# A change to a kernel

A Trainium2 kernel in raw Bass. Each change is traced through the code before it is run; then its result is given, and at the end why.

## The inputs

From the reference program:

~~~python
D_MODEL = 1024
BATCH = 1
SEQ = 512
DEPTH = 2
DEC_BATCH = 8
DEC_SEQ = 4
PAST_LEN = 2048
PAGE_SIZE = 128
N_HEADS = 8
N_KV_HEADS = 2
HEAD_DIM = D_MODEL // N_HEADS
KV_GROUP = N_HEADS // N_KV_HEADS
ROT_DIM = HEAD_DIM // 4
IDX_HEADS = 8
IDX_DIM = 64
IDX_ROT = IDX_DIM // 4
TOPK_MAX = 256
CONV_CH = D_MODEL
CONV_W = 3
D_FF = 4 * D_MODEL
N_META = 16
ROPE_THETA = 500000.0
QBLK = 128
LN_EPS = 1e-5
ALPHA = (2 * DEPTH) ** 0.25
BETA = (8 * DEPTH) ** -0.25
Q_W = N_HEADS * HEAD_DIM
KV_W = N_KV_HEADS * HEAD_DIM
IQ_W = IDX_HEADS * IDX_DIM
SPLITS = (Q_W, KV_W, KV_W, IQ_W, IDX_DIM, IDX_HEADS, CONV_CH, CONV_CH, CONV_CH, D_MODEL, D_MODEL)
P_TOTAL = Q_W + 2 * KV_W + IQ_W + IDX_DIM + IDX_HEADS + 3 * CONV_CH + 2 * D_MODEL
kernel_name = 'dsa_shortconv_gated_hybrid_step'
_drawn_inputs = setup_inputs
def setup_inputs(seed: int = 0) -> dict:
    key = jax.random.key(seed)
    ks = jax.random.split(key, 24)
    n_pages = PAST_LEN // PAGE_SIZE
    n_pool = (DEC_BATCH * n_pages * 5) // 4
    f32 = jnp.float32
    nrm = lambda k, s: jax.random.normal(k, s, f32)
    perm = jax.random.permutation(ks[0], n_pool)[:DEC_BATCH * n_pages]
    return {
        'x_prompt': nrm(ks[1], (BATCH, SEQ, D_MODEL)),
        'x_sample': nrm(ks[2], (DEC_BATCH, DEC_SEQ, D_MODEL)),
        'cache_k': nrm(ks[3], (DEPTH, n_pool, PAGE_SIZE, N_KV_HEADS, HEAD_DIM)),
        'cache_v': nrm(ks[4], (DEPTH, n_pool, PAGE_SIZE, N_KV_HEADS, HEAD_DIM)),
        'cache_idx_k': nrm(ks[5], (DEPTH, n_pool, PAGE_SIZE, IDX_DIM)),
        'state_conv': nrm(ks[6], (DEPTH, DEC_BATCH, CONV_W - 1, CONV_CH)),
        'page_table': perm.reshape(DEC_BATCH, n_pages).astype(jnp.int32),
        'meta_tokens': nrm(ks[7], (N_META, D_MODEL)),
        'w_in': nrm(ks[8], (DEPTH, D_MODEL, P_TOTAL)) * D_MODEL ** -0.5,
        'conv_w': nrm(ks[9], (DEPTH, CONV_W, CONV_CH)) * CONV_W ** -0.5,
        'w_attn_out': nrm(ks[10], (DEPTH, Q_W, D_MODEL)) * Q_W ** -0.5,
        'w_conv_out': nrm(ks[11], (DEPTH, CONV_CH, D_MODEL)) * CONV_CH ** -0.5,
        'w_o': nrm(ks[12], (DEPTH, D_MODEL, D_MODEL)) * (D_MODEL ** -0.5 * BETA),
        'ln1_g': 1.0 + 0.02 * nrm(ks[13], (DEPTH, D_MODEL)),
        'ln1_b': 0.02 * nrm(ks[14], (DEPTH, D_MODEL)),
        'w_up': nrm(ks[15], (DEPTH, D_MODEL, D_FF)) * D_MODEL ** -0.5,
        'w_down': nrm(ks[16], (DEPTH, D_FF, D_MODEL)) * (D_FF ** -0.5 * BETA),
        'ln2_g': 1.0 + 0.02 * nrm(ks[17], (DEPTH, D_MODEL)),
        'ln2_b': 0.02 * nrm(ks[18], (DEPTH, D_MODEL)),
    }
def setup_inputs(seed=0):
    import zlib
    import numpy as np
    out = dict(_drawn_inputs(seed))
    spreads = {}
    factors = {}
    for name, (base, spread) in spreads.items():
        noise = np.random.default_rng([zlib.crc32(name.encode()), seed]).standard_normal(out[name].shape)
        drawn = base * np.exp(spread * noise) if base else spread * noise
        out[name] = __import__('jax').numpy.asarray(drawn.astype(out[name].dtype))
    for name, factor in factors.items():
        out[name] = (out[name] * factor).astype(out[name].dtype)
    return out
~~~

## The kernel

This version passes the check below. Parts that the changes do not touch are left out, as marked.

~~~python
from contextlib import ExitStack, contextmanager
import concourse.bass as bass
from concourse import mybir
F32 = mybir.dt.float32
F32R = mybir.dt.float32r
BF16 = mybir.dt.bfloat16
I32 = mybir.dt.int32
U32 = mybir.dt.uint32
ACT = mybir.ActivationFunctionType
ALU = mybir.AluOpType
AX_X = mybir.AxisListType.X
P = 128
DM = 1024
KC = DM // P
DEPTH = 2
SEQ, N_META = 512, 16
RP = SEQ + N_META
NB, NS = 8, 4
RS = NB * NS
R = RP + RS
RH = R // 2
HEADS, KVH, HD = 8, 2, 128
# ... lines 23 to 27 left out
PAST, PAGE = 2048, 128
NPG = PAST // PAGE
TPP = PAST // P
KEYS_S = PAST + RS
# ... lines 32 to 48 left out
PTILES = TILES[:5]
# ... lines 50 to 53 left out
READY, HIDDEN = 56, 38
# ... lines 55 to 59 left out
def slot_use(ph):
    return 5 + 4 * ph
def gate_use(k, hh, i):
    n = 3 * hh + k
# ... lines 64 to 69 stand in the diff
PRE = (18, 3, 3)
GATE_UNITS, CONV_UNITS, LAST_FILL = 24, 8, 8
JOB_FILL = KC * (GATE_UNITS + CONV_UNITS) - sum(PRE) - LAST_FILL
SLOT_FILL = [JOB_FILL * (j + 1) // len(JOBS) - JOB_FILL * j // len(JOBS) for j in range(len(JOBS))]
# ... lines 74 to 91 left out
def apart(eng, started):
    eng.sem_inc(started, 1)
class Chain:
    def __init__(self, eng, sem, started):
        self.eng, self.sem, self.started, self.base, self.k = eng, sem, started, 0, 0
# ... lines 97 to 117 left out
def trunk_program(nc, a):
    with ExitStack() as ctx:
# ... lines 120 to 127 left out
        BIG = KC * R * 4
        X = sb("X", [P, KC, R], F32)
        off_axh, off_axl, off_ahh, off_ahl = (arena(n, BIG) for n in ("r_axh", "r_axl", "r_ahh", "r_ahl"))
        AXh, AXl = at("AXh", [P, KC, R], F32R, off_axh), at("AXl", [P, KC, R], F32R, off_axl)
        AHh, AHl = at("AHh", [P, KC, R], F32R, off_ahh), at("AHl", [P, KC, R], F32R, off_ahl)
# ... lines 133 to 160 left out
        RELU_S = [at(f"RELU_S{g}", [P, KEYS_S], F32, o) for g, o in enumerate((off_u, off_ahh))]
        UE = at("UE", [P, UE_W], F32, off_u)
        CY = at("CY", [P, R], F32, off_u + 2336)
        ICOS, ISIN = at("ICOS", [P, R], F32, off_u), at("ISIN", [P, R], F32, off_u + 2240)
        QCOS, QSIN = at("QCOS", [32, R], F32, off_u + 4480), at("QSIN", [32, R], F32, off_u + 6720)
        KI, KD = at("KI", [P, R], F32, off_u + 8960), at("KD", [P, R], F32, off_u + 11200)
        KDl = at("KDl", [P, R], F32R, off_u + 11200)
# ... lines 168 to 176 left out
        MT = [at(f"MT{i}", [P, R], F32, off_u + 2240 * i) for i in range(4)]
        NAT = [at(f"NAT{i}", [P, DM], F32, off_u + 4096 * i) for i in range(3)]
        ST = [sb(f"ST{s}", [P, KC, P], F32) for s in range(2)]
        WH = [sb(f"WH{s}", [P, KC, P], F32R) for s in range(2)]
# ... lines 181 to 184 left out
        KT = sb("KT", [P, KVH, R], F32)
        VN = sb("VN", [P, 6, KV_W], F32)
# ... lines 187 to 196 left out
        VT = at("VT", [P, KVH, R], F32, off_m)
        PALL = at("PALL", [P, P], F32, off_m + 1024)
        SCN = at("SCN", [P, P], F32, off_m + 2 * 4 * R)
        QIh = [at(f"QIh{c}", [P, RP], F32R, off_m + 8 * R + 4 * P + 4 * RP * c if c < 3 else off_u) for c in range(4)]
        SELF = at("SELF", [RS, 2, P], F32, off_m)
        SQ = at("SQ", [P, KC, RH], F32, off_m)
# ... lines 203 to 219 left out
        WIB = sb("WIB", [P, 2, RS], F32)
# ... lines 221 to 223 left out
        IDXH = sb("IDXH", [P, 4, NB], U32)
        top = sb("top", [P, 4, 8], F32)
        st = sb("st", [P, 16], F32)
        stp = sb("stp", [P, 2, 4], F32)
# ... lines 228 to 234 stand in the diff
            return PB[:, c, :] if c < 3 else PS[1][:, c - 3, :]
        def sc_bank(j):
            p, odd = j // 2, j % 2
            return 2 * odd if p >= 12 else 2 - 2 * (p % 2) + odd
        V1 = PB[:, 2:4, 0:RH]
        XT = [(0, 16)] + [(16 + P * j, P) for j in range(4)] + [(RP, RS)]
        def x_banks(t):
            return PS[t % 2] if t < 4 else PB[:, 2 * (t - 4):2 * (t - 4) + 2, :]
        def x_rows(t, hb):
            return x_banks(t)[:, hb, :].rearrange("p (c r) -> p c r", r=P)[:, :, 0:XT[t][1]]
        def sem(name):
            return ctx.enter_context(nc.semaphore(name))
# ... lines 247 to 250 left out
        half_mm, half_ea, half_ed, v1_ev = sem("half_mm"), sem("half_ea"), sem("half_ed"), sem("v1_ev")
        hid_ready = sem("hid_ready")
        evac_done = [sem(f"evac_done{s}") for s in range(2)]
        started = sem("started")
        a_ready = sem("a_ready")
# ... lines 256 to 261 stand in the diff
        qi_split = sem("qi_split")
        ki_t, ki_e, wi_mm, wib_ready = sem("ki_t"), sem("ki_e"), sem("wi_mm"), sem("wib_ready")
        kv_t, kv_e = sem("kv_t"), sem("kv_e")
        out_small = sem("out_small")
        out_k, out_v = [sem(f"out_k{i}") for i in range(2)], sem("out_v")
# ... lines 267 to 290 left out
        YT = [(16 + P * j, P) for j in range(4)] + [(RP, RS)]
        y_bank = (PS[0], PS[1], PS[0], PS[1], PB[:, 0:2, :])
# ... lines 293 to 371 left out
        def _(pool):
            def rest(s, n, slot):
                pool.wait_ge(hi_done[s], n + 1)
                pool.tensor_tensor(WL[slot][:, :, :], ST[s][:, :, :], WH[slot][:, :, :].bitcast(F32),
                                   ALU.subtract).then_inc(lo_done[s], 1)
# ... lines 377 to 382 left out
            for l in range(DEPTH):
# ... lines 384 to 413 left out
                def gather(j):
                    g, c, rows = j // 8, j % 4, (rows_k, rows_v)[j // 4 % 2]
# ... lines 416 to 463 left out
                def column_rests(ph, slots):
                    for t, slot in enumerate(slots):
                        rest(t % 2, l * USES[t % 2] + phase_use(t % 2, ph) + t // 2, slot)
# ... lines 467 to 473 left out
        def _(pe):
            for s in range(6):
                pe.sem_inc(mm_done[s], 1)
            def products(out, slot, hi, lo, k, r0, r1):
                for x, y in ((WH[slot], hi), (WL[slot], hi), (WH[slot], lo)):
                    mm = pe.matmul(out, x[:, k, :], y[:, k, r0:r1], start=(k == 0 and y is hi and x is WH[slot]),
                                   stop=(k == KC - 1 and y is lo))
                return mm
            def unit(s, u, e, hi, lo, ready=None, slot=None, out=None, after=a_ready):
                slot, out = s if slot is None else slot, PS[s] if out is None else out
                pe.wait_ge(lo_done[s], u + 2)
                if e is not None:
                    pe.wait_ge(evac_done[s], e + 1)
                for k in range(KC):
                    if ready is not None:
                        pe.wait_ge(after, ready + k)
                    mm = pair_products(out, slot, hi, lo, k)
                mm.then_inc(mm_done[slot], 1)
            def pair_products(out, slot, hi, lo, k):
                for x, y in ((WH[slot], hi), (WL[slot], hi), (WH[slot], lo)):
                    for h in range(2):
# ... lines 495 to 502 stand in the diff
                    pe.wait_ge(*ev)
# ... lines 504 to 510 stand in the diff
                    mm.then_inc(mm_done[slot], 1)
            def half_mean(q):
                pe.wait_ge(xs_ready, q + 1)
                h = q % 2
                pe.matmul(PB[:, 2 * h, 0:RH], ones[:, :], XS[:, RH * h:RH * h + RH], start=True, stop=True
                          ).then_inc(ln_sum, 1)
            def half_var(q):
                pe.wait_ge(ln_red, q + 1)
                h = q % 2
                pe.matmul(PB[:, 2 * h + 1, 0:RH], ones[:, :], SS[:, RH * h:RH * h + RH], start=True, stop=True
                          ).then_inc(ln_var, 1)
            pe.wait_ge(id_in, 16)
            for t, (c0, n) in enumerate(XT):
# ... lines 524 to 534 stand in the diff
                    return l * USES[s] + n
                x0 = l * READY + 1
                def p1_half(i):
# ... lines 538 to 545 stand in the diff
                    if l > 0 and i == 2:
                        half_var(4 * l - 1)
# ... lines 548 to 553 stand in the diff
                pe.wait_ge(half_ea, l * 24 + 10)
                unit(0, use(0, 3), l * PAIR_USES, AXh, AXl, slot=2)
                pe.wait_ge(half_ea, l * 24 + 12)
                unit(1, use(1, 3), l * PAIR_USES, AXh, AXl, slot=4)
                unit(0, use(0, 4), None, AXh, AXl, slot=5, out=PB[:, 2:4, :])
                def column_chunks(ph):
                    at_k = [0]
                    def go(n):
                        for _ in range(n):
# ... lines 563 to 567 left out
                            mm = pair_products(PS[s], s, AXh, AXl, k)
                            if k == KC - 1:
                                mm.then_inc(mm_done[s], 1)
# ... lines 571 to 576 left out
                for t, (c0, n) in enumerate(TILES):
                    tr = pe.transpose(PB[0:n, 0, 80 * t:80 * t + 72], KI[0:72, c0:c0 + n], ident[0:72, 0:72])
                tr.then_inc(ki_t, 1)
                pe.matmul(PB[:, 1, 0:RS], expand[ID:ID + IH, :], KI[ID:ID + IH, RP:R], start=True, stop=True)
# ... lines 581 to 584 left out
                for p in range(16):
                    r = 1 + p // 4
                    c0, n = PTILES[r]
# ... lines 588 to 595 left out
                    for k0 in range(0, KW[r], 512):
                        k1 = min(k0 + 512, KW[r])
                        for i, (x, y) in enumerate(((QIh[c], KDh), (QIl[:, c], KDh), (QIh[c], KDl))):
                            for odd in range(2):
                                hp = slice(ID * odd, ID * odd + ID)
                                mm = pe.matmul(PB[0:n, sc_bank(2 * p + odd) + k0 // 512, 0:k1 - k0], x[hp, c0:c0 + n],
                                               y[hp, k0:k1], start=(i == 0), stop=(i == 2))
                                if i == 2 and k1 == KW[r]:
                                    mm.then_inc(sc_mm, 1)
# ... lines 605 to 613 left out
                for t, (c0, n) in enumerate(TILES):
                    if t >= 2:
                        pe.wait_ge(kv_e, l * 6 + t - 1)
                    for h in range(KVH):
                        pe.transpose(PB[0:n, 2 + t % 2, P * h:P * h + P], KT[:, h, c0:c0 + n], ident[:, :])
                        tr = pe.transpose(PB[0:n, 2 + t % 2, 256 + P * h:256 + P * h + P], VT[:, h, c0:c0 + n],
# ... lines 620 to 632 left out
                def ik_scores(q):
# ... lines 634 to 640 left out
                    for par in range(2):
                        for j in range(4):
                            mm = pe.matmul(PB[32 * j:32 * j + 32, 2 + par, :],
                                           QS[ID * par:ID * par + ID, 4 * g + j].rearrange("p h s -> p (h s)"),
                                           KIT[j][ID * par:ID * par + ID, :], start=True, stop=True)
                    mm.then_inc(ss_step, 1)
# ... lines 647 to 652 left out
                for b in range(NB):
                    b4 = 32 * (b % 4)
                    mm = pe.matmul(PB[b4:b4 + 32, 0, 32 * (b // 4):32 * (b // 4) + 32],
                                   QS[0:ID, b].rearrange("p h s -> p (h s)"), KD[0:ID, RP:R], start=True, stop=True)
                mm.then_inc(ss_mm, 1)
# ... lines 658 to 664 left out
                for g in range(2):
                    mm = pe.matmul(PB[0:RS, 1, 0:RS], WIB[:, g, :], RELU_S[g][:, PAST:KEYS_S],
                                   start=(g == 0), stop=(g == 1))
                mm.then_inc(w_mm, 1)
# ... lines 669 to 671 left out
                def fill(n):
                    for _ in range(n):
# ... lines 674 to 680 left out
                        if u < GATE_UNITS:
                            mm = pair_products(PS[s], s, AXh, AXl, k)
                        else:
                            mm = pair_products(PS[s], s, AHh, AHl, k)
                        if k == KC - 1:
                            mm.then_inc(mm_done[s], 1)
                        fill_k[0] += 1
                def p_logits(j):
# ... lines 689 to 696 left out
                    for k0 in range(0, KW[r], 512):
# ... lines 698 to 703 left out
                        mm = pe.matmul(bank, q, KT[:, n, k0:k1], start=False, stop=True)
                    mm.then_inc(lp_mm, 1)
# ... lines 706 to 717 left out
                def p_values(j):
# ... lines 719 to 726 left out
                    for kt in range(keys(r)):
                        k1 = min(P, KW[r] - P * kt)
                        mm = pe.matmul(PB[:, 3, 0:m], VN[0:k1, kt, HD * n:HD * n + HD],
                                       PPT[j % 2][0:k1, m * kt:m * kt + m], start=(kt == 0), stop=(kt == keys(r) - 1))
                    mm.then_inc(op_mm, 1)
# ... lines 732 to 770 left out
                def gb_products(n):
                    for _ in range(n):
# ... lines 773 to 780 left out
                        mm = pair_products(PS[0], s, AXh, AXl, k)
                        if k == KC - 1:
                            mm.then_inc(mm_done[s], 1)
# ... lines 784 to 799 left out
                for g in range(2):
# ... lines 801 to 815 left out
                    def logits(q):
# ... lines 817 to 821 left out
                        for b4 in range(4):
                            mm = pe.matmul(PB[32 * b4:32 * b4 + 32, c, :],
                                           QP[:, 4 * g + b4, n].rearrange("p h s -> p (h s)"), KTX[4 * (q % 2) + b4][:, :],
                                           start=(n == 0), stop=False)
                        mm.then_inc(kt_mm, 1)
# ... lines 827 to 856 left out
                    def values(c):
# ... lines 858 to 862 left out
                        for j in range(w):
                            for b4 in range(4):
# ... lines 865 to 868 left out
                                mm = pe.matmul(out_s[32 * b4:32 * b4 + 32, :], pt, vv,
                                               start=(c == 0 and j == 0), stop=(c == 4))
                        mm.then_inc(pv_mm, 1)
# ... lines 872 to 893 left out
                for h in range(2):
                    for k in range(KC):
# ... lines 896 to 899 left out
                        mm = products(PS[0][:, h, 0:RH], 0, AXh, AXl, k, RH * h, RH * h + RH)
                mm.then_inc(mm_done[0], 1)
# ... lines 902 to 912 left out
                def up_halves(i0, i1):
                    for i in range(i0, i1):
                        t = i % 6
                        half_unit(i, t % 2, use(t % 2, phase_use(t % 2, MLP) + t // 2), tail[t],
                                  (half_ea, l * 24 + 9 + i) if i > 3 else (half_ed, l * 24 + 9 + i), AXh, AXl,
                                  ready=l * READY + 41 + KC * (i // 6) if t == 0 else None)
                apart(pe, started)
                for s in range(2):
                    unit(s, use(s, phase_use(s, WO)), l * PAIR_USES + slot_use(WO), AHh, AHl,
                         ready=l * READY + 33 if s == 0 else None)
# ... lines 923 to 934 left out
                for s in range(2):
                    pe.wait_ge(half_ea, l * 24 + 22 + 2 * s)
                    unit(s, use(s, phase_use(s, MLP) + 3), l * PAIR_USES + 34, AXh, AXl, slot=2 + s)
                def down(g, i, hidden):
                    for s in range(2):
                        unit(s, l * USES[s] + i + phase_use(s, MLP + 1 + 2 * g), l * PAIR_USES + i + (35 + 8 * g), AHh, AHl,
                             ready=hidden if s == 0 else None, after=hid_ready)
# ... lines 942 to 960 left out
            pe.wait_ge(half_ed, DEPTH * 24)
            pe.wait_ge(ln_aff, (DEPTH * 4 - 1) * KC)
            def y_transpose(t, c):
                c0, n = YT[t]
                return pe.transpose(y_bank[t][0:n, c // 4, P * (c % 4):P * (c % 4) + P], X[:, c, c0:c0 + n], ident[:, :])
# ... lines 966 to 979 left out
        def _(act):
            def high(s, u, slot, w):
                act.wait_ge(loaded[s], u * 16 + 16)
                act.wait_ge(mm_done[slot], w + 1)
                act.copy(WH[slot][:, :, :], ST[s][:, :, :]).then_inc(hi_done[s], 1)
# ... lines 985 to 991 left out
            def p1_high(l, j):
                s, slot = j % 2, P1_SLOT[j]
                high(s, l * USES[s] + j // 2, slot, l * SLOT_USES[slot] + P1_SLOT_USE[j])
            def half_done(l, group, i, slot, w):
                if i < 6:
                    act.wait_ge(half_mm, l * 24 + 6 * group + i + 1)
                else:
                    act.wait_ge(mm_done[slot], l * SLOT_USES[slot] + w + 2)
            def ln_squares(q):
                h = q % 2
                for p in range(2):
                    act.wait_ge(ln_dev, 2 * q + p + 1)
                    act.activation(SQ[:, 4 * p:4 * p + 4, :], X[:, 4 * p:4 * p + 4, RH * h:RH * h + RH], ACT.Square
                                   ).then_inc(ln_sq, 1)
            def ln_root(q):
                h = q % 2
                act.wait_ge(ln_var, q + 1)
                act.activation(SD[:, RH * h:RH * h + RH], PB[:, 2 * h + 1, 0:RH], ACT.Sqrt, bias=eps[:, 0:1]).then_inc(ln_sd, 1)
            def ln_shift(q, c0, c1, parts=True):
                h, j = q % 2, q // 2 % 2
                for c in range(c0, c1):
                    act.wait_ge(ln_norm, q * KC + c + 1)
                    x, b = X[:, c, RH * h:RH * h + RH], PL[:, 16 * j + 8 + c:16 * j + 9 + c]
                    if parts:
                        act.activation(AXh[:, c, RH * h:RH * h + RH], x, ACT.Identity, bias=b)
                    act.activation(x, x, ACT.Identity, bias=b).then_inc(ln_aff, 1)
            act.dma_start(ident[:, :], a["c_ident"]).then_inc(id_in, 16)
            srcs = [(a["meta_tokens"], 16)] + [(a["x_prompt"][0, P * t:P * t + P, :], P) for t in range(4)]
            srcs += [(a["x_sample"].rearrange("b s d -> (b s) d"), RS)]
# ... lines 1021 to 1035 stand in the diff
            act.copy(identb[:, :], ident[:, :])
            for h in range(GRP):
                act.copy(repb[:, 16 * h:16 * h + 16], ident[0:16, 0:16])
            act.mul(causb[:, :], caus[:, :], NEG_MASK)
            act.copy(selb[:, :, :], SELF[:, :, :])
            apart(act, started)
            for l in range(DEPTH):
                def use(s, n):
                    return l * USES[s] + n
# ... lines 1045 to 1052 stand in the diff
                    ln_squares(q)
                p1_half(1)
                p1_half(2)
                if l > 0:
# ... lines 1057 to 1065 left out
                p1_high(l, 6)
                p1_half(7)
                p1_half(8)
                p1_high(l, 7)
                p1_half(9)
                p1_high(l, 8)
# ... lines 1072 to 1076 left out
                for s, slot, dst in ((0, 2, KT[:, 1, :]), (1, 4, VT[:, 0, :])):
                    act.wait_ge(mm_done[slot], l * SLOT_USES[slot] + 3)
                    act.copy(halves(dst), PS[s][:, :, 0:RH]).then_inc(evac_done[s], 1)
                act.wait_ge(mm_done[5], l * SLOT_USES[5] + 3)
                act.copy(halves(VT[:, 1, :]), V1).then_inc(v1_ev, 1)
                def q_evac(u):
                    s, i = u % 2, u // 2
                    evac(s, l * USES[s] + i + phase_use(s, QH), l * SLOT_USES[s] + i + slot_use(QH),
                         lambda: act.copy(halves(Q[:, u, :]), PS[s][:, :, 0:RH]))
                def ga_evac(u):
                    s, i = u % 2, u // 2
                    evac(s, l * USES[s] + i + phase_use(s, GA), l * SLOT_USES[s] + i + slot_use(GA),
                         lambda: act.activation(halves(SG[:, u, :]), PS[s][:, :, 0:RH], ACT.Exp, scale=-1.0))
# ... lines 1090 to 1094 left out
                act.copy(WKN[:, 0:4, :], PB[:, 0, 0:320].rearrange("p (t d) -> p t d", t=4)[:, :, 0:72])
                act.copy(WKN[0:16, 4, :], PB[0:16, 0, 320:392])
                act.copy(WKN[0:RS, 5, :], PB[0:RS, 0, 400:472]).then_inc(ki_e, 1)
# ... lines 1098 to 1105 left out
                for r in range(1, 5):
                    n = PTILES[r][1]
                    for h in range(IH):
# ... lines 1109 to 1112 left out
                        act.activation(RELU_P[j % 2][0:n, 0:KW[r]],
                                       PB[0:n, sc_bank(j):sc_bank(j) + nb].rearrange("p b k -> p (b k)")[:, 0:KW[r]],
                                       ACT.Relu).then_inc(sc_relu, 1)
# ... lines 1116 to 1121 left out
                for t, (c0, n) in enumerate(TILES):
# ... lines 1123 to 1126 left out
                    act.copy(VN[0:n, t, :], PB[0:n, 2 + t % 2, 256:512]).then_inc(kv_e, 1)
# ... lines 1128 to 1148 left out
                for t in range(16):
# ... lines 1150 to 1152 left out
                    act.copy(KIT[t % 4][:, :], PB[:, t % 2, :]).then_inc(kit_e, 1)
# ... lines 1154 to 1165 left out
                act.copy(TKX[:, 0:512], PB[:, 0, :]).then_inc(tks_past, 1)
# ... lines 1167 to 1173 left out
                def gate_h(u):
# ... lines 1175 to 1181 left out
                    act.copy(UE[:, 2 + RP:UE_W].rearrange("p (b t) -> p b t", t=6)[:, :, 2:6],
                             PS[s][:, 1, RP - RH:RH].rearrange("p (b t) -> p b t", t=NS)).then_inc(evac_done[s], 1)
# ... lines 1184 to 1187 left out
                def fill_ends(a, n):
                    for u in gates_done(a, n):
# ... lines 1190 to 1192 left out
                        if u % 3 == 2:
# ... lines 1194 to 1196 left out
                            act.copy(AHh[:, c, :], CY[:, :]).then_inc(cy_high, 1)
# ... lines 1198 to 1226 left out
                def p_turned(j):
# ... lines 1228 to 1236 left out
                    act.copy(PPT[j % 2][:, 0:full], PB[:, 2, 0:full]).then_inc(pp_e, 1)
                def p_out(j):
# ... lines 1239 to 1243 left out
                    else:
                        act.copy(Q[:, c, P * r:P * r + P], PB[:, 3, 0:P]).then_inc(op_e, 1)
# ... lines 1246 to 1264 left out
                act.copy(CSN[0:16, 1, :], PB[0:16, 0, P:2 * P]).then_inc(cso_e, 1)
# ... lines 1266 to 1270 left out
                def gb_evac(u):
# ... lines 1272 to 1276 left out
                    act.activation(halves(GE[:, :]), PS[0][:, :, 0:RH], ACT.Exp, scale=-1.0).then_inc(evac_done[s], 1)
# ... lines 1278 to 1287 left out
                for g in range(2):
                    def k_copies(t0, t1):
                        for t in range(t0, t1):
# ... lines 1291 to 1298 left out
                            act.copy(KTX[t % 8][:, :], k_bank(t)).then_inc(kt_e, 1)
                    def o_columns(g):
                        act.wait_ge(ot_t, l * 2 + g + 1)
                        for n in range(KVH):
                            col = RP + NS * 4 * g
                            e = act.copy(Q[:, GRP * n:GRP * n + GRP, col:col + 4 * NS].rearrange("p h (b s) -> p b h s", s=NS),
# ... lines 1305 to 1307 left out
                    def pt_copy(c):
# ... lines 1309 to 1312 left out
                        act.copy(KTR[c % 4][0:kn, 0:w], pt_bank(c)[0:kn, 0:w]).then_inc(pt_e, 1)
# ... lines 1314 to 1325 left out
                    for c in (4, 0, 1, 2, 3):
                        src, w = (PB[:, c, :], 512) if c < 4 else (PS[1][:, 0, 0:RS], RS)
                        act.activation(PS_S[:, 512 * c:512 * c + w], src, ACT.Exp, bias=st[:, 5:6], scale=SC_HD,
# ... lines 1329 to 1346 left out
                def column_high(ph, t, slot, w):
                    high(t % 2, use(t % 2, phase_use(t % 2, ph) + t // 2), slot, l * SLOT_USES[slot] + w)
# ... lines 1349 to 1351 left out
                for t, slot, w in ((2, 2, 2), (3, 3, 1), (4, 4, 2), (5, 5, 2), (6, 0, 34), (7, 1, 34)):
                    column_high(WO, t, slot, w)
# ... lines 1354 to 1360 left out
                up_high(4)
                up_high(5)
                def up_half(i):
                    half_done(l, 2, i, (2, 3, 4, 5, 0, 1)[i % 6], (3, 2, 3, 3, 35, 35)[i % 6])
# ... lines 1365 to 1371 stand in the diff
                up_half(0)
                ln_squares(q)
                up_half(1)
                up_half(2)
# ... lines 1376 to 1389 left out
                def up_full(s, e, mm, slot, t, done):
                    act.wait_ge(mm_done[slot], mm)
                    act.wait_ge(hid_ready, done)
                    act.activation(halves(MT[s][:, :]), PS[s][:, :, 0:RH], ACT.Relu).then_inc(evac_done[s], 1)
                    act.wait_ge(evac_done[s], e + 2)
                    act.activation(AHh[:, t, :] if isinstance(t, int) else AHh[:, bass.ds(t, 1), :].rearrange("p o r -> p (o r)"),
                                   MT[s][:, :], ACT.Square).then_inc(relu_h, 1)
# ... lines 1397 to 1411 left out
                for t, slot, w in ((2, 2, 5), (3, 3, 4), (4, 4, 4), (5, 5, 4), (6, 0, 61), (7, 1, 61)):
                    column_high(MLP + 2 * NG - 1, t, slot, w)
                def next_high(j):
                    if l + 1 < DEPTH:
                        p1_high(l + 1, j)
# ... lines 1417 to 1428 left out
            def y_out(t, i, e):
                n = YT[t][1]
                act.wait_ge(y_t, t + 1)
                act.copy(NAT[i][0:n, :], y_bank[t][0:n].rearrange("p b k -> p (b k)")).then_inc(y_e, 1)
# ... lines 1433 to 1451 left out
        def _(dve):
            own = Chain(dve, dve_own, started)
            for s in range(2):
                dve.sem_inc(evac_done[s], 1)
            dve.memset(ones[:, :], 1.0 / DM)
# ... lines 1457 to 1469 stand in the diff
                    e = dve.tensor_scalar(IDXH[:, h, :], IDX[:, :], 4.0, float(h), ALU.mult, ALU.add)
                return e
            own.link(dve.tensor_scalar(IDX[:, :], PTB[:, :], float(PAGE // TPP), SEG[:, 0:1], ALU.mult, ALU.add))
            half_rows().then_inc(idx_ready, 1)
            dve.wait_ge(params_t, 1)
            own.link(dve.tensor_copy(PTT[:, :], PB[:, 0, 0:112]))
            def split(hi, lo, src):
                own.link(dve.tensor_copy(hi, src))
                dve.tensor_tensor(lo, src, hi.bitcast(F32), ALU.subtract).then_inc(a_ready, 1)
# ... lines 1479 to 1482 left out
            def ln_center(q):
                h = q % 2
                dve.wait_ge(ln_sum, q + 1)
                for p in range(2):
                    x = X[:, 4 * p:4 * p + 4, RH * h:RH * h + RH]
                    dve.tensor_tensor(x, x, PB[:, 2 * h, 0:RH].unsqueeze(1).to_broadcast([P, 4, RH]), ALU.subtract
                                      ).then_inc(ln_dev, 1)
            def ln_squares_sum(q):
# ... lines 1491 to 1494 left out
                dve.tensor_tensor(SS[:, RH * h:RH * h + RH], SQ[:, 0, :], SQ[:, 1, :], ALU.add).then_inc(ln_red, 1)
            def ln_inverse(q):
                rows = slice(RH * (q % 2), RH * (q % 2) + RH)
                dve.wait_ge(ln_sd, q + 1)
                own.link(dve.reciprocal(RSTD[:, rows], SD[:, rows]))
            def ln_scale(q, c0, c1, lows=True):
                h, j = q % 2, q // 2 % 2
                rows = slice(RH * h, RH * h + RH)
                for c in range(c0, c1 + 2 * (c1 == KC)):
                    if c < KC:
                        dve.scalar_tensor_tensor(X[:, c, rows], X[:, c, rows], PL[:, 16 * j + c:16 * j + c + 1], RSTD[:, rows],
                                                 ALU.mult, ALU.mult).then_inc(ln_norm, 1)
                    if c > 1 and lows:
                        dve.wait_ge(ln_aff, q * KC + c - 1)
                        dve.tensor_tensor(AXl[:, c - 2, rows], X[:, c - 2, rows], AXh[:, c - 2, rows].bitcast(F32),
                                          ALU.subtract).then_inc(a_ready, 1)
            for l in range(DEPTH):
# ... lines 1512 to 1529 left out
                for c in range(4):
                    dve.wait_ge(half_ea, l * 24 + max(8, 7 + c))
# ... lines 1532 to 1536 left out
                dve.wait_ge(half_ea, l * 24 + 11)
# ... lines 1538 to 1549 left out
                for h in range(KVH):
                    if h == 0:
                        dve.wait_ge(half_ea, l * 24 + 12)
# ... lines 1553 to 1570 left out
                for r in range(1, 5):
                    c0, n = PTILES[r]
# ... lines 1573 to 1718 left out
                def gate_b_rest(u):
# ... lines 1720 to 1722 left out
                    dve.tensor_tensor(AHl[:, c, :], CY[:, :], AHh[:, c, :].bitcast(F32), ALU.subtract).then_inc(a_ready, 1)
# ... lines 1724 to 1759 left out
                for b in range(4):
                    rows = slice(32 * b, 32 * b + 32)
# ... lines 1762 to 1783 left out
                for g in range(2):
# ... lines 1785 to 1790 left out
                    own.link(dve.reduce_max(st[:, 4:5], PS[1][:, 0, 0:RS], AX_X))
# ... lines 1792 to 1797 left out
                    else:
# ... lines 1799 to 1802 left out
                        for c in range(KC):
                            own.link(dve.tensor_copy(AXh[:, c, 0:RP], Q[:, c, 0:RP]))
                            dve.tensor_tensor(AXl[:, c, 0:RP], Q[:, c, 0:RP], AXh[:, c, 0:RP].bitcast(F32), ALU.subtract
# ... lines 1806 to 1815 left out
                own.link(dve.tensor_copy(AXh[:, :, RP:R], Q[:, :, RP:R]))
                dve.tensor_tensor(AXl[:, :, RP:R], Q[:, :, RP:R], AXh[:, :, RP:R].bitcast(F32), ALU.subtract
                                  ).then_inc(a_ready, KC)
                gb(7)
                with own.fori(4, 2 * 2) as i:
                    for s in range(2):
                        dve.wait_ge(mm_done[s], l * SLOT_USES[s] + i + (slot_use(AO) + 2))
                        dve.tensor_tensor(halves(MT[s][:, :]), PS[s][:, :, 0:RH], halves(chunk(SG, i * 2 + s)), ALU.mult
                                          ).then_inc(evac_done[s], 1)
                        dve.wait_ge(evac_done[s], l * PAIR_USES + i + (slot_use(AO) + 2))
                        own.link(dve.tensor_tensor(MT[s][:, :], MT[s][:, :], chunk(BB, i * 2 + s), ALU.add))
                        split(chunk(AHh, i * 2 + s), chunk(AHl, i * 2 + s), MT[s][:, :])
                def xs_add(t, rows, last=None):
                    if t == 0:
                        own.link(dve.tensor_copy(XS[:, rows], X[:, t, rows]))
                    elif t < KC - 1:
                        own.link(dve.tensor_tensor(XS[:, rows], XS[:, rows], X[:, t, rows], ALU.add))
                    else:
                        dve.tensor_tensor(XS[:, rows], XS[:, rows], X[:, t, rows], ALU.add).then_inc(xs_ready, 1)
                both = slice(0, R)
                def residual(x, z, scale):
                    if scale is None:
                        return dve.tensor_tensor(x, x, z, ALU.add)
                    return dve.scalar_tensor_tensor(x, x, scale, z, ALU.mult, ALU.add)
                def column_pair(e, w, scale):
                    for s in range(2):
                        dve.wait_ge(mm_done[s], l * SLOT_USES[s] + w + 2)
                        residual(halves(X[:, s, :]), PS[s][:, :, 0:RH], scale).then_inc(evac_done[s], 1)
                        dve.wait_ge(evac_done[s], l * PAIR_USES + e + 2)
                        xs_add(s, both)
                def column_half(group, i, scale, ws):
                    slot = (2, 3, 4, 5, 0, 1)[i % 6]
                    if i < 6:
                        dve.wait_ge(half_mm, l * 24 + 6 * group + i + 1)
# ... lines 1850 to 1856 stand in the diff
                    for i in range(7):
                        column_half(group, i, scale, ws)
                    ln_center(q)
                    column_half(group, 7, scale, ws)
                    ln_squares_sum(q)
                    column_half(group, 8, scale, ws)
                    column_half(group, 9, scale, ws)
                    ln_inverse(q)
                    ln_scale(q, 0, 4, lows=q < 4 * DEPTH - 2)
                    column_half(group, 10, scale, ws)
                    ln_scale(q, 4, KC, lows=q < 4 * DEPTH - 2)
                    column_half(group, 11, scale, ws)
                column_pair(slot_use(WO), slot_use(WO), ALPHA)
                column_halves(1, 4 * l, ALPHA, (2, 1, 2, 2, 34, 34))
                def hidden(n, h, hh, hl):
                    dve.wait_ge(relu_h, l * 38 + n + 1)
                    own.link(dve.tensor_tensor(h, h, h, ALU.mult))
                    dve.tensor_tensor(hl, h, hh.bitcast(F32), ALU.subtract).then_inc(hid_ready, 1)
                def up_half(i):
                    rows = slice(RH * (i // 6), RH * (i // 6) + RH)
                    hidden(i, MT[i % 4][:, rows], AHh[:, i % 6, rows], AHl[:, i % 6, rows])
# ... lines 1878 to 1889 left out
                for s in range(2):
                    hidden(12 + s, MT[s][:, :], AHh[:, 6 + s, :], AHl[:, 6 + s, :])
                for g in range(NG - 1):
                    with own.fori(4, 0) as i:
                        for s in range(2):
                            dve.wait_ge(mm_done[s], l * SLOT_USES[s] + i + (38 + 8 * g))
                            dve.wait_ge(evac_done[s], l * PAIR_USES + i + (36 + 8 * g))
                            x = halves(chunk(X, i * 2 + s))
                            residual(x, PS[s][:, :, 0:RH], ALPHA if g == 0 else None).then_inc(evac_done[s], 1)
                    with own.fori(4, 2 * 1) as i:
                        for s in range(2):
                            hidden(i * 2 + (14 + 8 * g + s), MT[s][:, :], chunk(AHh, i * 2 + s), chunk(AHl, i * 2 + s))
# ... lines 1902 to 1912 left out
def constants():
# ... lines 1914 to 1916 left out
    def table(rot, width):
# ... lines 1918 to 1920 left out
        cos, sin = np.ones((width, R), f), np.zeros((width, R), f)
# ... lines 1922 to 1972 left out
~~~

## The check

Each version is built for the chip and then run in the instruction-level simulator with its race detector on. The run must end, and the outputs must be finite and agree with the reference within bounds. A version can fail by a data race, a semaphore race, a deadlock, NaN or inf, wrong values, a read of memory that it has not written, or a refusal by the build. The simulator fills memory that was never written with NaN and refuses most reads of bytes that still belong to an earlier tile.

## Change 1, to the kernel above

~~~diff
--- before.py
+++ after.py
@@ -64,6 +64,9 @@
     return n % 2, i * 3 + (phase_use(n % 2, GATES) + n // 2)
 def gate_slot_use(k, hh, i):
     return i * 3 + (slot_use(GATES) + (3 * hh + k) // 2)
+def p1_rows(l, i):
+    cut = N_META + 2 * P if l == 0 else RH
+    return slice(0, cut) if i < 6 else slice(cut, R)
 JOBS = ([(0, 0), (0, 1), (0, 4), (0, 2), (0, 3)] + [(c, r) for c in (1, 2, 3) for r in range(4)]
         + [(4, 0), (4, 4), (4, 1), (4, 2), (4, 3)] + [(c, r) for c in (5, 6, 7) for r in range(4)])
 ROWS = (P, P, P, P, GRP * 16)
@@ -228,7 +231,7 @@
         eps, one = sb("eps", [P, 1], F32), sb("one", [P, 1], F32)
         PS = [ctx.enter_context(nc.psum_tensor(f"PS{s}", [P, 2, 512], F32)) for s in range(2)]
         PB = ctx.enter_context(nc.psum_tensor("PB", [P, 4, 512], F32))
-        HALF = [PS[i // 2][:, i % 2, 0:RH] for i in range(4)]
+        HALF = [PS[i // 2][:, i % 2, 0:R - N_META - 2 * P] for i in range(4)]
         def k_bank(t):
             return (PS[1][:, 0, :], PS[1][:, 1, :], PB[:, 2, :])[t % 3] if t < 16 else PS[1][:, 1 - t % 2, :]
         def pt_bank(c):
@@ -256,6 +259,7 @@
         dve_own = sem("dve_own")
         const_in, id_in, x_in = sem("const_in"), sem("id_in"), [sem(f"x_in{t}") for t in range(6)]
         setup_t, setup_e, setup_l = sem("setup_t"), sem("setup_e"), sem("setup_l")
+        x_high, x_low = sem("x_high"), sem("x_low")
         params_t = sem("params_t")
         idx_ready, tables_in, state_in, ik_in = sem("idx_ready"), sem("tables_in"), sem("state_in"), sem("ik_in")
         ki_ready, kv_ready, q_ready = sem("ki_ready"), sem("kv_ready"), sem("q_ready")
@@ -495,8 +499,9 @@
                         mm = pe.matmul(out[:, h, 0:RH], x[:, k, :], y[:, k, RH * h:RH * h + RH],
                                        start=(k == 0 and y is hi and x is WH[slot]), stop=(k == KC - 1 and y is lo))
                 return mm
-            def half_unit(i, s, u, slot, ev, hi, lo, ready=None):
+            def half_unit(i, s, u, slot, ev, hi, lo, ready=None, rows=None):
                 h = i // 6
+                rows = slice(RH * h, RH * h + RH) if rows is None else rows
                 if h == 0:
                     pe.wait_ge(lo_done[s], u + 2)
                 if ev is not None:
@@ -504,7 +509,7 @@
                 for k in range(KC):
                     if ready is not None:
                         pe.wait_ge(a_ready, ready + k)
-                    mm = products(HALF[i % 4], slot, hi, lo, k, RH * h, RH * h + RH)
+                    mm = products(HALF[i % 4][:, 0:rows.stop - rows.start], slot, hi, lo, k, rows.start, rows.stop)
                 if h == 0:
                     mm.then_inc(half_mm, 1)
                 else:
@@ -524,11 +529,13 @@
                 pe.wait_ge(x_in[t], 16)
                 if 2 <= t < 4:
                     pe.wait_ge(setup_e, t - 1)
+                    pe.wait_ge(setup_l, t - 1)
                 for c in range(KC):
                     tr = pe.transpose(x_banks(t)[:, c // 4, P * (c % 4):P * (c % 4) + n],
                                       XIN[t][0:n, P * c:P * c + P], ident[0:n, 0:n])
                 tr.then_inc(setup_t, 1)
-            pe.wait_ge(setup_e, 4)
+            pe.wait_ge(setup_e, 3)
+            pe.wait_ge(setup_l, 3)
             apart(pe, started)
             for l in range(DEPTH):
                 def use(s, n):
@@ -538,8 +545,12 @@
                     j = i % 6
                     ev = (half_ea, l * 24 + i - 3) if i > 3 else (half_ed, l * 24 + i - 3) if l > 0 else None
                     half_unit(i, j % 2, use(j % 2, j // 2), P1_SLOT[j], ev, AXh, AXl,
-                              ready=x0 + KC * (i // 6) if j == 0 else None)
+                              ready=x0 + KC * (i // 6) if j == 0 else None, rows=p1_rows(l, i))
                 for i in range(6):
+                    if l == 0 and i == 2:
+                        pe.wait_ge(setup_e, 4)
+                        pe.wait_ge(setup_l, 4)
+                        apart(pe, started)
                     p1_half(i)
                     if l > 0 and i == 0:
                         half_mean(4 * l - 1)
@@ -548,6 +559,7 @@
                 if l == 0:
                     pe.wait_ge(const_in, 16 * (NPG + 6 + 10))
                     pe.wait_ge(setup_e, 6)
+                    pe.wait_ge(setup_l, 6)
                     pe.transpose(PB[:, 0, 0:112], PALL[0:112, :], ident[0:112, 0:112]).then_inc(params_t, 1)
                 for i in range(6, 12):
                     p1_half(i)
@@ -1021,15 +1033,13 @@
             for t, (src, n) in enumerate(srcs):
                 act.dma_start(XIN[t][0:n, :], src).then_inc(x_in[t], 16)
             for t, (c0, n) in enumerate(XT):
-                if t == 2:
-                    for j in range(2):
-                        p1_high(0, j)
+                if t in (2, 3):
+                    p1_high(0, t - 2)
                 act.wait_ge(setup_t, t + 1)
                 for hb in range(2):
-                    act.copy(AXh[:, 4 * hb:4 * hb + 4, c0:c0 + n], x_rows(t, hb))
-                for hb in range(2):
-                    e = act.copy(X[:, 4 * hb:4 * hb + 4, c0:c0 + n], x_rows(t, hb))
-                e.then_inc(setup_e, 1)
+                    e = act.copy(AXh[:, 4 * hb:4 * hb + 4, c0:c0 + n], x_rows(t, hb))
+                e.then_inc(x_high, 1)
+                act.copy(X[:, 0:4, c0:c0 + n], x_rows(t, 0)).then_inc(setup_e, 1)
             for j in range(2, 6):
                 p1_high(0, j)
             act.wait_ge(const_in, 16 * (NPG + 6 + 10))
@@ -1045,8 +1055,8 @@
                 dsts = (QI[:, 0, :], QI[:, 1, :], QI[:, 2, :], QI[:, 3, :], KI[:, :], KT[:, 0, :])
                 def p1_half(i):
                     half_done(l, 0, i, P1_SLOT[i % 6], 0)
-                    h = i // 6
-                    act.copy(dsts[i % 6][:, RH * h:RH * h + RH], HALF[i % 4]).then_inc(half_ea, 1)
+                    rows = p1_rows(l, i)
+                    act.copy(dsts[i % 6][:, rows], HALF[i % 4][:, 0:rows.stop - rows.start]).then_inc(half_ea, 1)
                 q = 4 * l - 1
                 p1_half(0)
                 if l > 0:
@@ -1365,7 +1375,7 @@
                     if i > 3:
                         act.wait_ge(hid_ready, l * HIDDEN + i - 3)
                     h = slice(RH * (i // 6), RH * (i // 6) + RH)
-                    act.activation(MT[i % 4][:, h], HALF[i % 4], ACT.Relu).then_inc(half_ea, 1)
+                    act.activation(MT[i % 4][:, h], HALF[i % 4][:, 0:RH], ACT.Relu).then_inc(half_ea, 1)
                     act.wait_ge(half_ea, l * 24 + 12 + i + 1)
                     act.activation(AHh[:, i % 6, h], MT[i % 4][:, h], ACT.Square).then_inc(relu_h, 1)
                 q = 4 * l + 1
@@ -1457,13 +1467,16 @@
             dve.memset(eps[:, :], EPS)
             dve.memset(one[:, :], 1.0)
             for t, (c0, n) in enumerate(XT):
-                dve.wait_ge(setup_e, t + 1)
+                dve.wait_ge(x_high, t + 1)
                 apart(dve, started)
-                dve.tensor_tensor(AXl[:, :, c0:c0 + n], X[:, :, c0:c0 + n], AXh[:, :, c0:c0 + n].bitcast(F32),
-                                  ALU.subtract).then_inc(setup_l, 1)
-                if t in (3, 5):
-                    dve.wait_ge(setup_l, t + 1)
+                for hb in range(2):
+                    e = dve.tensor_tensor(AXl[:, 4 * hb:4 * hb + 4, c0:c0 + n], x_rows(t, hb),
+                                          AXh[:, 4 * hb:4 * hb + 4, c0:c0 + n].bitcast(F32), ALU.subtract)
+                e.then_inc(x_low, 1)
+                if t in (2, 5):
+                    dve.wait_ge(x_low, t + 1)
                     apart_drain(dve).then_inc(a_ready, KC)
+                dve.tensor_copy(X[:, 4:8, c0:c0 + n], x_rows(t, 1)).then_inc(setup_l, 1)
             dve.wait_ge(const_in, 16 * (NPG + 6 + 10))
             def half_rows():
                 for h in range(4):
@@ -1850,7 +1863,7 @@
                     else:
                         dve.wait_ge(mm_done[slot], l * SLOT_USES[slot] + ws[i % 6] + 2)
                     t, rows = 2 + i % 6, slice(RH * (i // 6), RH * (i // 6) + RH)
-                    residual(X[:, t, rows], HALF[i % 4], scale).then_inc(half_ed, 1)
+                    residual(X[:, t, rows], HALF[i % 4][:, 0:RH], scale).then_inc(half_ed, 1)
                     dve.wait_ge(half_ed, l * 24 + 12 * (group // 2) + i + 1)
                     xs_add(t, rows)
                 def column_halves(group, q, scale, ws):
~~~

### Trace

1. Hunks in order.
- `p1_rows(l, i)`: new first-phase split, `cut` = 272 for l=0 and 280 for l=1.
- `HALF`: width goes from 280 to 560-16-256 = 288 fp32, in PS[0]/PS[1].
- New semaphores `x_high`, `x_low`.
- `half_unit`: new `rows` argument; output sliced to its length.
- PE transposes: also wait on `setup_l`. The gate after them is setup_e 3 and setup_l 3.
- PE first phase: passes `rows`, gates on setup 4 before i=2, and on `setup_l` 6 before the params transpose.
- ACT setup: `p1_high(0,0)` at t=2 and `p1_high(0,1)` at t=3; AXh copies increment `x_high`, X chunks 0:4 increment `setup_e`.
- ACT `p1_half`, ACT `up_half`, DVE `column_half`: slices of HALF.
- DVE setup: AXl straight from PSUM, `a_ready` at t=2 and t=5, X chunks 4:8 with `setup_l`.

2. Do shapes and banks fit? `XT` is (0,16), (16,128), (144,128), (272,128), (400,128), (528,32). For l=0, units 0..5 take rows 0:272, exactly tiles 0,1,2. Units 6..11 take 272:560, 288 wide, 1152 bytes of a 2048-byte bank. For l=1 both halves are 280. The matmul output slice, moving slice and evacuation `dsts[i % 6][:, rows]` all use the same `rows`, so lengths agree. MLP units pass no `rows` and get 280, matching `HALF[i % 4][:, 0:RH]` on ACT and DVE.

3. Are the operands ready at the first unit? Unit 0 waits `a_ready` at 1+k, k=0..7. The DVE reaches t=2 after `x_high` 3, subtracts tiles 0..2, waits `x_low` 3, then `apart_drain(dve).then_inc(a_ready, KC)` gives 8. Every wait 1..8 is met by that increment, with AXh and AXl rows 0:272 written. Unit 6 waits 9..16, met by the t=5 increment after `x_low` 6. Units 1..5 and 7..11 follow in PE order. While units 0..5 read columns 0:272, the remaining writes are at columns 272 and up: no shared bytes.

4. PSUM reuse by transposes. Tile 0 is in PS[0], 1 in PS[1], 2 in PS[0], 3 in PS[1], 4 in PB 0:2, 5 in PB 2:4. Tile 2 waits setup_e 1 and setup_l 1. The former comes from ACT's last read of tile 0 (`X[:, 0:4]`), the latter from the DVE's last read (`X[:, 4:8]`). The two subtractions precede that DVE copy and ACT's AXh copies precede its X copy; ScalarE and VectorE queues are strict FIFO. Tile 3 waits for 2 and 2. Both readers are covered.

5. PSUM reuse by units. Units 0 and 1 write PS[0] banks 0 and 1 after setup_e 3 and setup_l 3, so tile 2 is fully read. Unit 2 writes PS[1] bank 0: `if l == 0 and i == 2` waits for 4 and 4, covering tile 3, and unit 3 follows. Units 4 and 5 wait half_ea 1 and 2. The params transpose into PB bank 0 waits 6 and 6, so tiles 4 and 5 are read out. No printed l=0 instruction writes PB earlier.

6. Can it lock? DVE setup waits only on `x_high`, from ACT, and on its own `x_low`. ACT waits on `setup_t` and, inside `p1_high`, on `loaded` and on `mm_done`, seeded by the PE's six increments. PE at t=2 needs setup counts from tile 0, which ACT finishes before `p1_high(0,0)`; at t=3 it needs those from tile 1, also before it. Then setup_e 3 needs ACT past `p1_high(0,0)` and tile 2, both without PE units. `p1_high(0,1)` keeps its place ahead of jobs 2..5, so slots and uses are unchanged. The loop closes.

7. Is a wait lost for X? ACT now writes chunks 0:4 and the DVE 4:8. The DVE's later `residual(halves(X[:, s, :])...)` waits on PE matmuls issued after PE saw setup_e 6 and setup_l 6, so both writers are ordered before it. ACT's later reads of X wait `ln_dev`. The removed `setup_l` self-wait is replaced by the `x_low` one before each `a_ready` increment.

8. Consumers of the uneven halves. The DVE waits `max(8, 7 + c)` of `half_ea` for chunk c, and unit 6+c is increment 7+c, so both row ranges are in. KI waits 11 and KT[:, 0] waits 12, equally whole. PE's full units wait 10 (banks of units 8, 9) and 12 (10, 11). Counts do not change. Lines 1512 to 1529 are left out, and nothing is assumed of them.

9. Operand rules. `tensor_tensor` takes PSUM `x_rows` and SBUF AXh: one tensor from PSUM, allowed. Shapes are [128,4,n] on all three operands. Values are those formerly copied to X, fp32 in and out, so AXl is unchanged numerically.

10. Do ACT and DVE meet in one bank? After `x_high` t+1, ACT's `act.copy(X[:, 0:4, ...], x_rows(t, 0))` and the DVE's hb=0 subtraction both read bank 0 of the same tile, and no line orders them. The Trainium skill's PSUM page says two engines on one bank and quadrant collide on the chip, reads against reads included. This is a real hazard on silicon. For the check it counts only if its detector treats two reads as a conflict. Both only read, so neither order changes a byte, and no write is concurrent in that bank. Whether the detector models read-against-read collisions is not settled by any printed line; this stays open.

11. Weighing: ordering of every write against its readers closes, counts and shapes agree, no lock is seen. The riskiest new access is the DVE's PSUM read of `x_rows(t, hb)`, closed against overwriting by `pe.wait_ge(setup_l, t - 1)` and the later gates at 3, 4 and 6. The remaining risk is the shared-bank read of step 10, which would surface as B. The likelier forecast is a pass, with that reservation.

Verdict before the run: it passes the check (chance of passing: 64 in 100).

### Result

The version failed with a data race.

~~~text
PsumBankConflict: PSUM bank conflict (core 0): DVE READ(PS0) and the earlier Activation READ(PS0) both use PSUM bank 0, partitions 0-31, and nothing orders them: the earlier instruction is Activation instruction #10 and engine DVE is only synchronized with Activation instructions through #9.
Prior Instruction I-16300 : ACT TensorCopy out=[dt.float32@X_set:[[4480, 128], [560, 4], [1, 16]]] in=[dt.float32@PS0_set:[[1024, 128], [128, 4], [1, 16]]]  update:S[setup_e]++1
Current Instruction I-19975 : DVE TensorTensor out=[dt.float32r@AXl_50_set:[[4480, 128], [560, 4], [1, 16]]] in=[dt.float32@PS0_set:[[1024, 128], [128, 4], [1, 16]], dt.float32@AXh_49_set:[[4480, 128], [560, 4], [1, 16]]] op=AluOpType.subtract 
~~~

## Trying a fix

Step 10 found it: the message's Activation instruction #10 is the X copy from PS0 bank 0, while DVE, synchronized through #9 by `x_high`, subtracts there. Only the first subtraction meets it. Waiting for `setup_e` there, after subtracting bank 1, orders both reads in all six tiles.

~~~diff
--- before.py
+++ after.py
@@ -1470,5 +1470,7 @@
                 dve.wait_ge(x_high, t + 1)
                 apart(dve, started)
-                for hb in range(2):
+                for hb in (1, 0):
+                    if hb == 0:
+                        dve.wait_ge(setup_e, t + 1)
                     e = dve.tensor_tensor(AXl[:, 4 * hb:4 * hb + 4, c0:c0 + n], x_rows(t, hb),
                                           AXh[:, 4 * hb:4 * hb + 4, c0:c0 + n].bitcast(F32), ALU.subtract)
~~~

After `x_high`, ACT touches only the first bank of the tile, and the DVE enters it after `setup_e` t + 1. The DVE's second-bank reads follow ACT's high copies. ACT increments `setup_e` without needing that DVE step, so no cycle arises, and every count stays. What remains is a fault hidden behind this early stop, perhaps in the left-out lines that meet the 272-row split, which keeps the chance below certainty. Chance of passing: 77 in 100.

The patched version passed the check.

The run confirms that the patched version passes the check; it was not run on a chip. The patch cures the fault: the DVE enters the first bank of each tile only after ACT's X copy there has completed. It gives up the overlap of those two reads, so the `a_ready` increments at t=2 and t=5 now follow `setup_e` t + 1. ACT's X copy may still overlap the DVE's second-bank subtraction.

## Why change 1 failed

The deciding rule is on the Trainium skill's PSUM page: two engines need an ordering per bank and quadrant, reads against reads included. On a chip an overlap raises `PSUM_COLLISION` and mostly returns wrong data. Before the change the DVE waited for `setup_e` and subtracted from `X` in SBUF, so ACT alone read these banks.

The trace in hindsight. Step 10 found the exact pair, cited the rule, and then drew back: "Both only read, so neither order changes a byte". The page it cites says the opposite of that inference: colliding readers mostly get wrong data. Step 10 was right that no printed line settled the detector's view: the check names data races without saying whether two PSUM reads count, and the message shows that they do. The missing order itself followed from the printed lines, and the cited page already made it a fault on the chip. Step 11 then ranked it below a pass.

Step 6 says ACT finishes the setup counts of tile 0; `setup_l` comes from the DVE, though the no-deadlock conclusion still holds. Step 4 is right about PE reuse but checks readers only against the next writer; the question of reader against reader was left to step 10. The patched version's pass fits both conclusions.

To carry over. When a change makes a second engine read a PSUM bank that another engine still reads, check that a wait orders every such pair of accesses: two reads of one bank and quadrant by different engines need an ordering just as a write would.
